# A change to a kernel

A Trainium2 kernel in raw Bass. Each change is traced through the code before it is run; then its result is given, and at the end why.

## The inputs

From the reference program:

~~~python
D_MODEL = 1024
BATCH = 1
SEQ = 1024
DEPTH = 1
HEAD_DIM = 64
ATTN_HEADS_PER_GROUP = 8
DILATED_GROUPS = ((128, 1), (512, 4), (2048, 16))
N_GROUPS = 3
ATTN_WIDTH = ATTN_HEADS_PER_GROUP * HEAD_DIM
N_ATTN_HEADS = N_GROUPS * ATTN_HEADS_PER_GROUP
QBLOCK = 128
N_BUCKETS = 32
MAX_DISTANCE = 2048
RWKV_HEADS = 8
RWKV_HEAD_SIZE = 64
RWKV_WIDTH = RWKV_HEADS * RWKV_HEAD_SIZE
DECAY_LORA = 64
AAA_LORA = 64
GN_EPS = 64e-5
RMS_EPS = 1e-6
QKV_COLS = 3 * N_GROUPS * ATTN_WIDTH
OFF_ATTN_GATE = QKV_COLS
OFF_RWKV = OFF_ATTN_GATE + ATTN_WIDTH
RWKV_SHIFT_COLS = 3 * RWKV_WIDTH + DECAY_LORA + AAA_LORA
OFF_RWKV_GATE = OFF_RWKV + RWKV_SHIFT_COLS
OFF_MERGE = OFF_RWKV_GATE + RWKV_WIDTH
IN_COLS = OFF_MERGE + 2 * D_MODEL
DEPTH_2 = 2
N_A_LAYERS = DEPTH_2 // 2
N_B_LAYERS = DEPTH_2 - N_A_LAYERS
CHUNK = 128
A_WIDTH = 2 * D_MODEL
A_GROUPS = 8
A_GROUP_CH = A_WIDTH // A_GROUPS
N_Q_HEADS = D_MODEL // HEAD_DIM
N_KV_HEADS = 4
Q_PER_KV = N_Q_HEADS // N_KV_HEADS
def setup_inputs(seed=0):
    out = dict(first_inputs(seed))
    for name, value in second_inputs(seed + 1).items():
        if name != "x":
            out[name + "_2"] = value
    return out
def setup_inputs(seed=0):
    import zlib
    import numpy as np
    out = dict(_drawn_inputs(seed))
    spreads = {}
    factors = {'rwkv_ln_b': 5.25, 'a_ln_g_2': 2.926, 'a_ln_b_2': 6.997}
    for name, (base, spread) in spreads.items():
        noise = np.random.default_rng([zlib.crc32(name.encode()), seed]).standard_normal(out[name].shape)
        drawn = base * np.exp(spread * noise) if base else spread * noise
        out[name] = __import__('jax').numpy.asarray(drawn.astype(out[name].dtype))
    for name, factor in factors.items():
        out[name] = (out[name] * factor).astype(out[name].dtype)
    return out
~~~

## The kernel

This version passes the check below. Parts that the changes do not touch are left out, as marked.

~~~python
from contextlib import ExitStack
import math
import numpy as np
import concourse.bass as bass
from concourse import mybir
F32 = mybir.dt.float32
F32R = mybir.dt.float32r
ALU = mybir.AluOpType
ACT = mybir.ActivationFunctionType
P = 128
T = 1024
D = 1024
HALF = 512
KT = D // P
PAIRS = 4
GROUPS = 3
DILATION = (1, 4, 16)
ATTN = 512
C = 64
NCH = T // C
OFF_Q, OFF_K, OFF_V = 0, 1536, 3072
OFF_ZA, OFF_R, OFF_RK, OFF_RV, OFF_LORA, OFF_ZR = 4608, 5120, 5632, 6144, 6656, 6784
# ... lines 23 to 29 stand in the diff
KB = 1024
def shape_constants():
    r = np.arange(P)
    j = r % C
    t = np.arange(C)
    ident = np.eye(P)
    blocks = (r[:, None] // C == r[None, :] // C)
    ones = np.ones((P, P))
    centre = ident - blocks / C
    strict, incl = j[:, None] < t[None, :], j[:, None] <= t[None, :]
    levels = []
    s = 1
    while s < C:
        levels.append((t[None, :] // (2 * s) == j[:, None] // (2 * s)) & (t[None, :] // s % 2 == 1) & (j[:, None] // s % 2 == 0))
        s *= 2
    ident2 = j[:, None] == t[None, :]
    causal = r[:, None] <= r[None, :]
    q, c = r[:, None], np.arange(2 * P)[None, :]
    dist = P + q - c
    far = np.where((dist >= 0) & (dist < P), dist, FAR)
    pick = [(r[:, None] % C == 32 * th + np.arange(P)[None, :] // C) for th in range(2)]
    packed = np.concatenate([np.asarray(x, np.float32) for x in (ident, blocks, ones, centre, strict, incl, *levels, ident2, causal, far, *pick)], axis=1)
    return packed
def bias_tiles(rel_bias):
    q, c = np.arange(P)[:, None], np.arange(2 * P)[None, :]
    rel = P + q - c
    tiles = np.empty((PAIRS, GROUPS, P, 2, 2 * P), rel_bias.dtype)
    for g, dil in enumerate(DILATION):
        d = np.maximum(rel, 0) * dil
        ratio = np.log(np.maximum(d, 1).astype(np.float32) / 16) / np.float32(math.log(2048 / 16))
# ... lines 60 to 64 left out
        for p in range(PAIRS):
            for hh in range(2):
                tiles[p, g, :, hh, :] = np.where(ok, rel_bias[:, 8 * g + 2 * p + hh][bucket], rel_bias.dtype.type(-FAR))
    return tiles.reshape(PAIRS * GROUPS, P, 2, 2 * P)
# ... lines 69 to 79 left out
def build(nc, d, out):
    ctx = ExitStack()
    with ctx:
        base = (nc.sbuf_base + 255) // 256 * 256
        def at(name, kb, shape, dt=F32):
            n = int(np.prod(shape[1:])) * 4
            assert kb * KB + n <= 207 * KB + 512, (name, kb, n)
            return nc.alloc_sbuf_tensor_at(name, list(shape), dt, offset=base + int(kb * KB))
# ... lines 88 to 135 left out
        st_den = at("row_den", 202, [P, 8, 66])
        pick_raw = at("pick_raw", 102, [P, 2 * P])
        pick = at("pick", 126.25, [P, 2 * P], F32R)
        rw_max = at("rows_max", 188, [34, GROUPS, HALF])
        rw_den = at("rows_den", 194, [34, GROUPS, HALF])
        rw_one = at("rows_best", 200, [34, HALF])
        weight = [at("weight_rows", 96, [P, GROUPS, HALF], F32R)] * (PAIRS - 1) + [at("weight_rows_last", 146, [P, GROUPS, HALF], F32R)]
        mixed_r = [at(f"mixed_{i}", kb, [P, T]) for i, kb in enumerate((128, 136, 132, 140))]
        negm = stat[:, 64:80]
        upw = at("lora_up", 205.5, [P, 512])
        oF = at("o_f32", 96, [P, 8, T])
        lora = at("lora", 96, [P, T])
        rT, rkT, bon = at("r_t", 100, [P, T]), at("rk_t", 104, [P, T]), at("bonus", 108, [P, T])
        AM = at("a_mats", 128, [P, 2, NCH, 3, C])
        BK = at("b_k", 152, [P, NCH, 2, C])
        vpad = at("v_padded", 160, [P, C + T + C])
        raw_of = (rT[:], rkT[:], vpad[:, C:C + T])
        reset = at("chunk_reset", 201, [P, T])
        ksq, kgain = at("k_squares", 164.5, [P, T]), at("k_gain", 168.5, [P, T])
        rkr, kmod, kka = at("r_k_products", 173, [P, T]), at("k_mod", 177, [P, T]), at("kk_a", 181, [P, T])
        logw, cum = at("log_decay", 185, [P, T]), at("cum_decay", 189, [P, T])
        aT, kk = at("a_t", 193, [P, T]), at("kk_t", 197, [P, T])
        ec = at("e_cum", 201, [P, T])
        BKt = at("bk_rows", 164.5, [P, NCH, P])
        SV = at("state_and_v", 172.5, [P, 2, 2, NCH, C])
        Tm, TT = at("inv", 188.5, [P, NCH, C]), at("inv_t", 192.5, [P, NCH, C])
        Xs = at("inv_x", 196.5, [P, NCH, C])
        AmT = at("a_level", 152, [P, 2, NCH, C])
        Aab = at("a_ab", 200.5, [P, NCH, C])
# ... lines 165 to 170 stand in the diff
        gates = at("merge_gates", 32, [P, 2 * KT, T])
        mhi, mlo = at("merged_hi", 160, [P, KT, T], F32R), at("merged_lo", 32, [P, KT, 2, T], F32R)
        y1 = at("block1_out", 96, [P, KT, T])
        xt2 = at("x_again", 128, [P, KT, T])
        nsq = at("norm_squares", 192, [P, T])
        nsum = at("norm_sum", 196, [P, T])
        nrs = at("norm_rstd", 200, [P, T])
        sq_buf = (nsq, nsum)
        h2hi, h2lo = at("h2_hi", 32, [P, KT, T], F32R), at("h2_lo", 64, [P, KT, T], F32R)
        vln = at("mlp_v", 128, [P, 8, AW])
        wsT = at("ws_t", 96, [P, 8, P])
        rowsum = at("ws_rowsum", 100, [P, 8, P])
        bsb = at("bs_rows", 104, [P, 8, P])
        wsr = at("ws_raw", 108, [P, 8, P])
        btile = at("b_tile", 112, [P, P])
        zg = at("mlp_z", 116, [P, T])
        ug = at("mlp_u", 192, [P, T])
        sg = at("mlp_s", 196, [P, T])
        vg = at("mlp_vg", 124, [P, T])
        scaled_g = at("scaled_product", 120, [P, 2, HALF])
        yhi, ylo = at("mlp_y_hi", 32, [P, 16, T], F32R), at("mlp_y_lo", 128, [P, 8, AW], F32R)
        y2 = at("block2a_out", 96, [P, KT, T])
        res = at("residual", 32, [P, KT, T])
        xnhi, xnlo = at("xn_hi", 128, [P, KT, T], F32R), at("xn_lo", 160, [P, KT, T], F32R)
        kd = at("k_dup", 96, [P, 4, T])
        vt2 = at("v_rows", 112, [P, 8, 256])
        q2 = at("q2_t", 120, [P, 2, T])
        v2T = at("v2_t", 192, [P, T])
        ys = at("swa_y", 32, [P, QP, T])
        zs2 = at("z2_silu", 64, [P, 2, T])
        neg2 = at("neg_logits2", 72, [P, 4, 256])
        pr2 = at("prob2", 76, [P, 2, 4, 256])
        pts2 = at("prob2_t", 84, [P, 4, 256])
        scaled_s = at("scaled_product2", 92, [P, 2, HALF])
        den2 = stat[:, 352:368].rearrange("p (b x) -> p b x", b=2)
        alibi = at("alibi_tile", 88, [P, 2, 2, 256])
        yshi = [at(f"swa_y_hi{i}", kb, [P, T], F32R) for i, kb in enumerate((192, 196, 96, 100, 104, 120, 108, 124))]
        yslo = at("swa_y_lo", 32, [P, QP, T], F32R)
        x3_stage, ident_r = at("x3_stage", 204, [P, HALF]), at("ident_r", 206, [P, P], F32R)
        yg = at("out_rows", 64, [P, 8, D])
        x3r = at("x3_rows", 128, [P, 8, D])
        gain_row = at("gain_row", 160, [P, D])
        whi_x, wlo_x = at("w_hi_last", 166, [P, KT, P], F32R), at("w_lo_last", 170, [P, KT, P], F32R)
        sq_junk = at("row_squares", 176, [P, HALF])
        row_sq, row_var = stat[:, 128:144], stat[:, 144:152]
        oA_d = nc.dram_tensor("attn_out_scratch", (PAIRS, P, T), F32).ap()
        x2_d = nc.dram_tensor("x2_scratch", (P, KT, T), F32).ap()
        gates_d = nc.dram_tensor("gates_scratch", (P, 2 * KT, T), F32).ap()
        x3_d = nc.dram_tensor("x3_scratch", (T, D), F32).ap()
        units = []
        def unit(name, w, rows, col, nk=KT):
            units.append((name, w[rows:rows + nk * P, col:col + P].rearrange("(k p) n -> p k n", p=P), nk))
        w_in = d["w_in"][0]
        for p in range(PAIRS):
            for g in range(GROUPS):
                for off in (OFF_Q, OFF_K, OFF_V):
                    unit("qkv", w_in, 0, off + g * ATTN + p * P)
            unit("za", w_in, 0, OFF_ZA + p * P)
        U_R = len(units)
        unit("lora", w_in, 0, OFF_LORA)
# ... lines 231 to 246 stand in the diff
            unit("ua", d["w_up_attn"][0], 0, j * P, 4)
            unit("ur", d["w_up_rwkv"][0], 0, j * P, 4)
        U_O = len(units)
        for j in range(KT):
            unit("wo", d["w_out"][0], 0, j * P)
        U_V = len(units)
        wa = d["a_w_in_2"][0]
        for i in range(16):
            unit("mv", wa, 0, AW + i * P)
        U_UZ = len(units)
        for i in range(16):
            unit("mu", wa, 0, i * P)
            unit("mz", wa, 0, 2 * AW + i * P)
        U_AO = len(units)
        for j in range(KT):
            unit("ao", d["a_w_out_2"][0], 0, j * P)
            unit("ao", d["a_w_out_2"][0], D, j * P)
        U_KV = len(units)
        for w in ("w_k_2", "w_v_2"):
            for j in range(2):
                unit("kv", d[w], 0, j * P)
        U_QZ = len(units)
        QZ = [(kind == "z", int(i)) for kind, i in ("q0", "q1", "z0", "q2", "z1", "q3", "q4", "z2", "q5", "z3", "q6", "q7", "z4", "z5", "z6", "z7")]
        for z, i in QZ:
            unit("qz", d["b_w_in_2"][0], 0, D * z + i * P)
        U_BO = len(units)
        for ch in range(2):
            for kp in range(4):
                w = d["b_w_out_2"][0][2 * P * kp:2 * P * (kp + 1), HALF * ch:HALF * ch + HALF]
                units.append(("bo", w.rearrange("(k p) n -> p k n", p=P), KT))
        U_END = len(units)
        S_SLOTS = 4 * QP + 6
        S_STEPS = 16 * len(QZ)
        step_in = [S_STEPS * s // S_SLOTS for s in range(S_SLOTS + 1)]
        ends_in = {s: [(z, i, U_QZ + j, h) for j, (z, i) in enumerate(QZ) for h in range(2) if step_in[s] < 16 * j + 8 * h + 8 <= step_in[s + 1]]
                   for s in range(S_SLOTS)}
        z_slot = {i: s for s in range(S_SLOTS) for z, i, u, h in ends_in[s] if z and h}
        gate_slot = {i: max(4 * i + 9, z_slot[i] + 1) for i in range(QP)}
        unit_q = {i: U_QZ + j for j, (z, i) in enumerate(QZ) if not z}
        x3_slot = {4 + 2 * j: j for j in range(16)}
        LOW_AFTER = {U_QZ + 5: (0,), U_QZ + 7: (1,), U_QZ + 10: (2,), U_QZ + 12: (3,), U_QZ + 15: (4,), U_QZ + 16: (5,), U_QZ + 17: (6, 7)}
        outs_before, n = [], 0
        for u in range(U_END):
            outs_before.append(n)
            n += not (U_AO <= u < U_KV and (u - U_AO) % 2 == 0 or u >= U_BO)
        BY_POOL = (True, False, True, False)
        SUMS_BEFORE = [sum(1 if b else KT for b in BY_POOL[:n]) for n in range(len(BY_POOL) + 1)]
        ADDS = KT - 2
        sq_add = {}
        for m, (u0, per) in enumerate(((U_O, 1), (U_AO, 2))):
            for k in range(1, KT - 1):
                sq_add.setdefault(min(u0 + per * k + per + 1, U_END - 1), []).append((m, k))
        def side_plan(p):
            total = 16 * (U_SIDE[p + 1] - U_SIDE[p])
            counts = {f"pre{f}": SIDE_PRE[f] * (p > 0) for f in range(4)}
            counts.update({"in": SIDE_IN, "norm": SIDE_NORM, "bonus": SIDE_BONUS if p else SIDE_BONUS + 4})
# ... lines 303 to 311 stand in the diff
                n += k
            assert n == total
            return plan
        chunk_half = (range(NCH // 2), range(NCH // 2, NCH))
        SIDE = [side_plan(p) for p in range(PAIRS)]
        quads = [(p, g, t) for p in range(PAIRS) for g in range(GROUPS) for t in range(4)]
        slot_of = {20 * p + 6 * g + 7 + t: c for c, (p, g, t) in enumerate(quads)}
        quad = [(i, i // 2, i % 2) for i in range(4)]
        pairwise = (quad[0], quad[2], quad[1], quad[3])
        v_slot = {20 * p + 6 * g + 7: 3 * p + g for p in range(PAIRS) for g in range(GROUPS)}
        A_SLOTS = 20 * PAIRS
        def slot_unit(s):
            return (s % 2, s // 2) if s < 4 else (s // 2, s % 2)
        def bank_use(u, h):
            return (h, u) if u < 2 else (u, h)
        A_END = 20 * PAIRS + 8
        LAST = PAIRS - 1
        stat_slots = {20 * p + 23 + j: [(p, j)] for p in range(LAST) for j in range(4)}
        stat_slots.update({20 * LAST + 23: [(LAST, 0), (LAST, 1)], 20 * LAST + 24: [(LAST, 2), (LAST, 3)]})
        best_slots = {20 * p + (27 if p < LAST else 25): p for p in range(PAIRS)}
        den_slots = {20 * p + (28 if p < LAST else 26): p for p in range(PAIRS)}
        weight_slots = {20 * p + (29 if p < LAST else 26): p for p in range(PAIRS)}
        low_slots = {20 * p + (30 if p < LAST else 27): p for p in range(PAIRS)}
        blend_slots = {20 * p + 31 + b: (p, b) for p in range(LAST) for b in range(6)}
        oa_slots = {20 * p + 38: p for p in range(LAST)}
        def stat_bank(p, j):
            return (MB[:], S2[:, 0:HALF], S2[:, HALF:], MB[:])[j] if p == LAST else MB[:]
        def key_blocks(g, n):
            first = n == 0 if g == 0 else (n % 2 == 0 if g == 1 else True)
            return (1,) if first else (0, 1)
# ... lines 342 to 361 left out
        def E(name):
            if name not in made:
                made[name] = sem(name)
            return made[name]
# ... lines 366 to 399 left out
        def _(pool):
# ... lines 401 to 403 left out
            for u in range(U_END):
# ... lines 405 to 413 left out
                elif 2 < u < U_END - 1:
# ... lines 415 to 433 left out
                for p in range(PAIRS - 1):
                    i = u - 2 - (U_SIDE[p + 1] - 4)
                    if 0 <= i < 3:
                        for h in range(2):
                            pool.wait_ge(g_evac[h], outs_before[u - 2] + 1)
                        for ts in parts(T - 1, 256):
                            Q(pool.tensor_tensor(raw_of[i][:, 1 + ts.start:1 + ts.stop], raw_of[i][:, 1 + ts.start:1 + ts.stop], oF[:, 5 + p, ts], ALU.add), E("mixed_next") if ts.stop == T - 1 else None)
        @block.tensor
        def _(pe):
            def gemm_step(u, h, k, hi, lo, start=True, stop_=True):
# ... lines 444 to 450 left out
                first, last = start and k == 0, stop_ and k == nk - 1
                pe.matmul(G[b][:], whi[:, s, k, :], hi(k, h), start=first, stop=False)
                pe.matmul(G[b][:], whi[:, s, k, :], lo(k, h), start=False, stop=False)
                m = pe.matmul(G[b][:], wlo[:, s, k, :], hi(k, h), start=False, stop=last)
# ... lines 455 to 564 left out
            def side(p, place):
                for i in range(*SIDE[p][place]):
                    gemm_step(U_SIDE[p] + i // 16, i // 8 % 2, i % 8, *H1)
            def spread(dst, col, done):
                for n in range(8):
                    for hh, r in enumerate(rows2):
                        m = pe.matmul(dst[r, n * P:n * P + P], stat[:, col + 2 * n + hh:col + 2 * n + hh + 1].to_broadcast([P, C]), ident, start=True, stop=True)
# ... lines 572 to 576 left out
            for p in range(PAIRS):
                pe.wait_ge(E("lora_tanh"), 1)
                pe.wait_ge(E("up_in"), 32)
                if p == 0:
                    pe.wait_ge(E("stat_in"), 4 * PAIRS)
# ... lines 582 to 592 left out
                if p == 0:
                    for b in range(6):
                        spread_weight(LAST, b)
                        gemm_step(U_SIDE[0], 0, b, *H1)
                    for b in range(6, 8):
                        gemm_step(U_SIDE[0], 0, b, *H1)
                    pe.wait_ge(E("blended"), 6 * PAIRS)
                else:
                    side(p, "in")
                pe.wait_ge(E("k_sq"), p + 1)
                head_sums(ksq, "knorm_full")
                side(p, "norm")
# ... lines 605 to 612 left out
                side(p, "bonus")
# ... lines 614 to 622 left out
                side(p, "amat0")
                for f in range(4):
# ... lines 625 to 629 left out
                    if f == 1:
                        side(p, "amat1")
                side(p, "amat2")
                pe.wait_ge(E("amat_done"), 2 * p + 1)
                products(1)
                side(p, "amat3")
                for f in range(5):
# ... lines 637 to 644 left out
                    side(p, f"rows{f}")
                pe.wait_ge(E("a_level"), 6 * p + 1)
                pe.wait_ge(E("amat_done"), 2 * p + 2)
                for hf in range(2):
# ... lines 649 to 652 left out
                    side(p, f"inv{hf}")
                for lv in range(1, 6):
                    pe.wait_ge(E("a_level"), 6 * p + lv + 1)
                    for hf in range(2):
# ... lines 657 to 661 left out
                        side(p, f"inv{4 * lv - 2 + hf}")
                    for hf in range(2):
# ... lines 664 to 671 left out
                        m.then_inc(E("inv_full"), 1)
                        side(p, f"inv{4 * lv + hf}")
                pe.wait_ge(E("vr_even"), 4 * p + 4)
                pe.wait_ge(E("vr_odd"), 5 * p + 5)
                pe.wait_ge(E("inv_sb"), 12 * p + 12)
                for c in range(NCH):
                    n = NCH * p + c
                    pe.wait_ge(E("state"), n + 1)
                    for hh, r in enumerate(rows2):
                        m = pe.matmul(PV[r, 0:C], AM[:, hh, c, 0, :], SV[:, hh, 0, c, :], start=True, stop=True)
                    m.then_inc(E("sx_full"), 1)
                    side(p, f"scan{3 * c}")
                    pe.wait_ge(E("sx_sb"), n + 1)
                    for hh, r in enumerate(rows2):
                        m = pe.matmul(MB[r, 0:C], TT[r, c, :], xs[r, :], start=True, stop=True)
                    m.then_inc(E("su_full"), 1)
                    side(p, f"scan{3 * c + 1}")
                    pe.wait_ge(E("su_even"), n + 1)
                    pe.wait_ge(E("su_odd"), n + 1)
                    if c < NCH - 1:
                        for hh, r in enumerate(rows2):
                            m = pe.matmul(PT2[r, 0:C], BKt[:, c, C * hh:C * hh + C], SV[:, hh, 1, c, :], start=True, stop=True)
                        m.then_inc(E("ss_full"), 1)
                    for hh, r in enumerate(rows2):
                        o = S2[r, c * C:c * C + C]
                        pe.matmul(o, SV[:, hh, 0, c, :], AM[:, hh, c, 2, :], start=True, stop=False)
                        m = pe.matmul(o, SV[:, hh, 1, c, :], AM[:, hh, c, 1, :], start=False, stop=True)
                    if c == NCH - 1:
                        m.then_inc(E("y_full"), 1)
# ... lines 701 to 720 stand in the diff
                    for h in range(2):
                        gemm_half(U_M + 2 * j + i, h, *src, ready=(lambda k, h: pe.wait_ge(E("low_part"), PART["o"] + 4 * i + k + 1)) if j + h == 0 else None)
            sums = [0, 0]
            def sum_tile(buf, start, stop_):
                for i in range(8):
                    m = pe.matmul(PV[:, i:i + 1], buf[:, i * P:i * P + P], ones[:, 0:1], start=start and i == 0, stop=stop_ and i == 7)
                return m
            def sum_squares(k):
                pe.wait_ge(E("sq"), KT * sums[1] + k + 1)
                sum_tile(sq_buf[k % 2], k == 0, k == KT - 1).then_inc(E("sq_used"), 1)
            def sum_product():
                pe.wait_ge(E("sq_added"), ADDS * (sums[1] // 2 + 1))
                sum_tile(sq_buf[0], True, False)
                pe.wait_ge(E("sq"), KT * (sums[1] + 1))
                sum_tile(sq_buf[1], False, True).then_inc(E("sq_used"), 1)
            def spread_rstd():
                sums[1] += 1
                pe.wait_ge(E("rstd"), sums[1])
                for i in range(8):
                    m = pe.transpose(S2[:, i * P:i * P + P], stat[:, 344 + i:345 + i].to_broadcast([P, P]), ident)
                m.then_inc(E("rstd_full"), 1)
            MG = moving(mhi, mlo[:, :, 0, :])
            for j in range(KT):
                for h in range(2):
                    gemm_half(U_O + j, h, *MG, ready=(lambda k, h: pe.wait_ge(E("low_part"), PART["m"] + k + 1)) if j == 0 and h == 0 else None)
            sum_product()
            spread_rstd()
            H2 = moving(h2hi, h2lo)
            for k in range(KT):
# ... lines 750 to 890 left out
            def bank_free(n):
                if n == 0:
                    pe.wait_ge(E("x3_sb"), 17)
                elif n < 3:
                    pe.wait_ge(E("ttr_done"), len(quads) + 4 * QP)
                elif n < 5:
                    pe.wait_ge(E("pt_done"), len(quads) + 4 * QP)
                elif n == 5:
# ... lines 899 to 901 left out
            for ch in range(2):
                for kps in ((0,), (1,), (2,), (3,)) if ch == 0 else ((0,), (1,), (2, 3)):
# ... lines 904 to 906 left out
                    for n in range(8):
# ... lines 908 to 918 left out
                        elif n == 7:
                            m.then_inc(w_used, 1)
        @block.vector
        def _(dve):
# ... lines 923 to 954 left out
            def biased(c):
# ... lines 956 to 963 left out
                for i, hh, ti in quad:
                    n = 2 * t + ti
                    lo = key_blocks(g, n)[0] * P
                    col = 32 * g + hh
                    V(v.tensor_tensor_reduce(out=negl[:, i, lo:256], in0=S2[:, i * 256 + lo:i * 256 + 256], in1=bias_t[:, gi % 2, hh, lo:256],
                                             scale=-1.0, scalar=3e38, op0=ALU.add, op1=ALU.min, accum_out=st_max[:, n, col:col + 1]),
# ... lines 970 to 1012 left out
            for s in range(A_END):
# ... lines 1014 to 1033 left out
                if s < A_SLOTS:
# ... lines 1035 to 1042 left out
                    elif r == 9:
# ... lines 1044 to 1056 left out
            def low_of_o(k):
                dve.wait_ge(E("high_part"), PART["o"] + k + 1)
                V(v.tensor_tensor(olo[:, k, :], oF[:, k, :] if k >= 4 else oA[k][:], ohi[:, k, :].bitcast(F32), ALU.subtract), E("low_part"))
            for p in range(PAIRS):
# ... lines 1061 to 1117 left out
                for f in range(4):
                    bank = (PV, MB)[f % 2][:].rearrange("p (w x c) -> p w x c", w=4, x=2)
                    dve.wait_ge(E("vr_tr"), 5 * p + f + 1)
                    for kind in range(2):
                        V(v.tensor_copy(SV[hi_, 0, kind, 4 * f:4 * f + 4, :], bank[hi_, :, 0, :]), E("vr_even") if kind else None)
# ... lines 1123 to 1130 left out
                bank = [slice(HALF * hf, HALF * hf + HALF) for hf in range(2)]
                def rows(ap, hf):
                    return ap[:, ch[hf]].rearrange("p c t -> p (c t)")
                for hf in range(2):
                    dve.wait_ge(E("inv_first"), 2 * p + hf + 1)
                    V(v.tensor_tensor(Tm[:, ch[hf]], PT2[:, bank[hf]].rearrange("p (c t) -> p c t", t=C), ident2.unsqueeze(1).to_broadcast([P, 8, C]), ALU.add), E("inv_sb"))
                for lv in range(1, 6):
                    for hf in range(2):
                        dve.wait_ge(E("invx_full"), 10 * p + 2 * lv - 1 + hf)
                        V(v.tensor_copy(rows(Xs, hf), S2[:, bank[hf]]), E("invx_sb"))
                    if lv < 5:
                        level_of(lv + 1)
                    for hf in range(2):
                        dve.wait_ge(E("inv_full"), 10 * p + 2 * lv - 1 + hf)
                        if lv < 5:
                            V(v.tensor_tensor(rows(Tm, hf), rows(Tm, hf), PT2[:, bank[hf]], ALU.add))
                        V(v.tensor_tensor(rows(TT, hf), rows(TT, hf), S2[:, bank[hf]], ALU.add), E("inv_sb"))
                V(v.memset(SV[lo_, 0, 0, 0, :], 0.0))
                V(v.memset(SV[hi_, 1, 0, 0, :], 0.0), E("state"))
                for c in range(NCH):
                    n = NCH * p + c
                    dve.wait_ge(E("sx_full"), n + 1)
                    V(v.tensor_copy(xs[:], PV[:, 0:C]), E("sx_sb"))
                    for hh, r in enumerate(rows2):
                        V(v.tensor_scalar(se[r, :], SV[r, hh, 0, c, :], e_end[r, c:c + 1], None, ALU.mult))
                    dve.wait_ge(E("su_full"), n + 1)
                    V(v.tensor_copy(SV[lo_, 0, 1, c, :], MB[lo_, 0:C]), E("su_even"))
                    if c < NCH - 1:
                        dve.wait_ge(E("ss_full"), 15 * p + c + 1)
                        for hh, r in enumerate(rows2):
# ... lines 1161 to 1167 stand in the diff
                    V(v.scalar_tensor_tensor(z[:, cs], z[:, cs], 1.0, G[h][:], ALU.add, ALU.mult), emptied(u, h))
                if p == PAIRS - 1:
                    low_of_o(0)
                dve.wait_ge(E("centred_full"), p + 1)
                dve.wait_ge(E("y_sq"), p + 1)
                V(v.tensor_scalar(yc[:], PT2[:], half_ln_w[:, one], None, ALU.mult), E("y_centred"))
                dve.wait_ge(E("var_full"), p + 1)
                V(v.tensor_scalar(stat[:, 128:144], PV[:, 0:16], 1.0 / C, GN_EPS, ALU.mult, ALU.add), E("y_var"))
                V(v.tensor_tensor(yc[:], yc[:], z, ALU.mult))
                dve.wait_ge(E("y_sd"), p + 1)
                V(v.reciprocal(stat[:, 128:144], stat[:, 128:144]), E("y_rstd"))
                V(v.scalar_tensor_tensor(bon[:], bon[:], chan["rwkv_ln_b"][:, one], z, ALU.add, ALU.mult))
                if p == PAIRS - 1:
                    low_of_o(1)
                    low_of_o(2)
                dve.wait_ge(E("y_rstd_full"), p + 1)
                V(v.tensor_tensor(yc[:], yc[:], S2[:], ALU.mult), E("y_normed"))
                V(v.scalar_tensor_tensor(z, bon[:], 0.5, yc[:], ALU.mult, ALU.add), E("pair_done"))
            for k in range(3, 8):
                low_of_o(k)
            def merged_low(j):
                dve.wait_ge(E("high_part"), PART["m"] + j + 1)
                V(v.scalar_tensor_tensor(mlo[:, j, 0, :], gates[:, 2 * j + 1, :], 0.5, mhi[:, j, :].bitcast(F32), ALU.mult, ALU.subtract), E("low_part"))
            for j in range(KT):
                u = U_M + 2 * j
                dve.wait_ge(E(f"load_{j // 2}"), 32)
                for i in range(2):
                    for h in range(2):
                        cs = slice(HALF * h, HALF * h + HALF)
                        wait_full(dve, u + i, h)
                        V(v.scalar_tensor_tensor(gates[:, 2 * j + i, cs], gates[:, 2 * j + i, cs], 1.0, G[h][:], ALU.add, ALU.mult), emptied(u + i, h))
                V(v.tensor_tensor(gates[:, 2 * j + 1, :], gates[:, 2 * j, :], gates[:, 2 * j + 1, :], ALU.add), E("merged"))
# ... lines 1200 to 1203 left out
            def rstd():
                norms[0] += 1
                col = stat[:, 344:352]
                dve.wait_ge(E("sq_used"), SUMS_BEFORE[norms[0]])
                V(v.tensor_scalar(col, PV[:, 0:8], 1.0 / D, EPS, ALU.mult, ALU.add), E("norm_var"))
                dve.wait_ge(E("norm_sd"), norms[0])
                V(v.reciprocal(col, col), E("rstd"))
                dve.wait_ge(E("nrs"), norms[0])
            half_n = [0]
            def scaled(u, h, buf):
# ... lines 1214 to 1218 left out
                V(v.tensor_tensor(buf[:, h, :], G[h][:], nrs[:, HALF * h:HALF * h + HALF], ALU.mult), emptied(u, h))
# ... lines 1220 to 1308 left out
            def biased2(c):
# ... lines 1310 to 1312 left out
                for x, hh, ti in quad:
                    lo = P if 2 * t + ti == 0 else 0
                    col = c % 2 * 4 + x
                    V(v.tensor_tensor_reduce(out=neg2[:, x, lo:256], in0=S2[:, x * 256 + lo:x * 256 + 256], in1=alibi[:, i % 2, hh, lo:256],
                                             scale=-1.0, scalar=3e38, op0=ALU.add, op1=ALU.min, accum_out=negm[:, col:col + 1]))
# ... lines 1318 to 1383 left out
        def _(act):
# ... lines 1385 to 1432 left out
            def exps(c):
# ... lines 1434 to 1437 left out
                for i, hh, ti in quad:
                    n = 2 * t + ti
                    lo = key_blocks(g, n)[0] * P
                    col = 32 * g + hh
                    A(a.activation(prob[:, i, lo:256], negl[:, i, lo:256], ACT.Exp, bias=st_max[:, n, col:col + 1], scale=-1.0, accum_out=st_den[:, n, col:col + 1]),
# ... lines 1443 to 1462 left out
            def raw_half(u, h, dst, mixed_sb, col):
                cs = slice(HALF * h, HALF * h + HALF)
                wait_full(act, u, h)
                A(a.activation(dst[:, cs], G[h][:], ACT.Copy, scale=less_mix[:, col:col + 1]))
                A(a.activation(mixed_sb[:, cs], G[h][:], ACT.Copy, scale=mix[:, col:col + 1]), emptied(u, h))
# ... lines 1468 to 1475 left out
            for s in range(A_END):
# ... lines 1477 to 1481 left out
                    exps(slot_of[s])
                for p, j in stat_slots.get(s, ()):
                    stat_rows(p, j)
                if s in best_slots:
                    weight_exp(best_slots[s])
                if s in weight_slots:
                    weight_high(weight_slots[s])
                if s < A_SLOTS:
                    u, h = slot_unit(s)
                    p, r = u // 10, u % 10
                    g, gi = r // 3, 3 * p + r // 3
                    if r == 9:
                        wait_full(act, u, h)
                        if p >= 2:
                            act.wait_ge(E("fin_done"), 2 * p - 2)
                        A(a.activation(zs[p % 2][:, HALF * h:HALF * h + HALF], G[h][:], ACT.Tanh, scale=0.5), E("z_tanh"))
                    elif r % 3 < 2:
                        v, b = bank_use(u, h)
                        wait_full(act, v, b)
                        if gi >= 2:
                            act.wait_ge(E("s_full"), 4 * (gi - 1))
                        dst = (qT, kT)[r % 3]
                        A(a.activation(perm_half(dst[:, gi % 2, :], g, h), nat_half(G[b][:], g), ACT.Copy, scale=(0.125, 1.0)[r % 3]), emptied(v, b))
                else:
                    first_half(s - A_SLOTS)
                if s == A_SLOTS + 4:
                    act.wait_ge(E("mixed"), 1)
                    A(a.activation(lora[0:64, :], lora[0:64, :], ACT.Tanh), E("lora_tanh"))
            lo_, hi_ = slice(0, 64), slice(64, 128)
# ... lines 1511 to 1524 stand in the diff
                        if i == 2:
                            act.wait_ge(E("vr_tr"), 5 * p + 5)
# ... lines 1527 to 1533 stand in the diff
                        if 16 * n > 0:
                            act.wait_ge(E("gate_out"), 16 * n)
                        A(a.activation(buf, G[h][:], ACT.Tanh, scale=0.5), emptied(u, h))
                        act.dma_start(gates_d[:, j, HALF * h:HALF * h + HALF], buf).then_inc(E("gate_out"), 16)
            act.wait_ge(E("w_low"), PAIRS)
            half_rate = -0.5 * math.exp(-0.5)
            for p in range(PAIRS):
                one = slice(p, p + 1)
                if p == 0:
                    act.wait_ge(E("mixed"), 4)
                else:
                    act.wait_ge(E("mixed_next"), 3 * p)
                A(a.activation(ksq[:], rkT[:], ACT.Square, scale=chan["rwkv_k_k"][:, one]), E("k_sq"))
                act.wait_ge(E("a_full"), p + 1)
                A(a.activation(aT[:], PT2[:], ACT.Tanh, bias=half_a0[:, one], scale=0.5), E("a_tanh"))
                A(a.activation(kgain[:], aT[:], ACT.Identity, bias=less_k_a[:, one], scale=half_k_a[:, one]), E("k_gain"))
                act.wait_ge(E("lw_full"), p + 1)
                A(a.activation(logw[:], S2[:], ACT.Tanh, bias=half_w0[:, one], scale=0.5), E("lw_tanh"))
                A(a.activation(logw[:], logw[:], ACT.Copy, bias=half_rate, scale=half_rate), E("logw"))
                A(a.activation(aT[:], aT[:], ACT.Copy, bias=0.5, scale=0.5), E("a_sig"))
                side_out(p, "in")
                if p == 0:
                    attn_out(LAST)
                act.wait_ge(E("knorm_sb"), p + 1)
                A(a.activation(stat[:, 112:128], stat[:, 112:128], ACT.Sqrt), E("k_sqrt"))
                act.wait_ge(E("cum"), p + 1)
                A(a.activation(ec[:], cum[:], ACT.Exp))
                A(a.activation(logw[:], logw[:], ACT.Exp))
                A(a.activation(cum[:], cum[:], ACT.Exp, scale=-1.0), E("exps"))
                side_out(p, "norm")
                side_out(p, "bonus")
                side_out(p, "amat0")
                for f in range(4):
                    act.wait_ge(E("bk_tr"), 4 * p + f + 1)
                    A(a.activation(BKt[:, 4 * f:4 * f + 4, :], (PV, MB)[f % 2][:].rearrange("p (n c) -> p n c", n=4), ACT.Copy), E("bk_rows"))
                    if f == 1:
                        side_out(p, "amat1")
                side_out(p, "amat2")
                side_out(p, "amat3")
                for f in range(5):
                    bank = (PV, MB)[f % 2][:].rearrange("p (w x c) -> p w x c", w=4, x=2)
                    act.wait_ge(E("vr_tr"), 5 * p + f + 1)
                    w0, w1 = 4 * f, min(4 * f + 4, 17)
                    s0 = 1 if w0 == 0 else 0
                    for kind in range(2):
                        A(a.activation(SV[lo_, 1, kind, w0 + s0 - 1:w1 - 1, :], bank[lo_, s0:w1 - w0, 1, :], ACT.Copy), E("vr_odd") if kind else None)
                for f in range(5):
                    side_out(p, f"rows{f}")
                for i in range(22):
                    side_out(p, f"inv{i}")
                if p == PAIRS - 1:
                    act.wait_ge(E("inv_sb"), 12 * PAIRS)
                    for k in range(4):
                        act.dma_start(oA[k][:], oA_d[k]).then_inc(E("oa_in"), 16)
                for c in range(NCH):
                    side_out(p, f"scan{3 * c}")
                    act.wait_ge(E("su_full"), NCH * p + c + 1)
                    A(a.activation(SV[hi_, 1, 1, c, :], MB[hi_, 0:C], ACT.Copy), E("su_odd"))
                    side_out(p, f"scan{3 * c + 1}")
                    side_out(p, f"scan{3 * c + 2}")
                act.wait_ge(E("y_full"), p + 1)
                A(a.activation(yT[:], S2[:], ACT.Copy), E("y_sb"))
                if p == PAIRS - 1:
                    act.wait_ge(E("oa_in"), 64)
                    for k in range(3):
                        A(a.activation(ohi[:, k, :], oA[k][:], ACT.Copy), E("high_part"))
                act.wait_ge(E("centred_full"), p + 1)
                A(a.activation(ysq[:], PT2[:], ACT.Square), E("y_sq"))
                load_table(ACT.Sqrt)
                act.wait_ge(E("y_var"), p + 1)
                A(a.activation(stat[:, 128:144], stat[:, 128:144], ACT.Sqrt), E("y_sd"))
# ... lines 1605 to 1612 stand in the diff
                    act.wait_ge(E("pair_done"), k - 3)
# ... lines 1614 to 1619 stand in the diff
            act.wait_ge(w_used, U_O)
            for k in range(KT):
                act.dma_start(xt2[:, k, :], d["x_columns"][k]).then_inc(E("x_again"), 16)
            sq_n = [0, 0]
            def square(src, k):
                n = sq_n[1]
                if k < 2:
                    if SUMS_BEFORE[n] > 0:
                        act.wait_ge(E("sq_used"), SUMS_BEFORE[n])
                elif BY_POOL[n]:
                    act.wait_ge(E("sq_added"), ADDS * (n // 2) + k - 1)
                else:
                    act.wait_ge(E("sq_used"), SUMS_BEFORE[n] + k - 1)
                A(a.activation(sq_buf[min(k, 1) if BY_POOL[n] else k % 2][:], src[:, k, :], ACT.Square), E("sq"))
            def root():
                sq_n[1] += 1
                act.wait_ge(E("norm_var"), sq_n[1])
                A(a.activation(stat[:, 344:352], stat[:, 344:352], ACT.Sqrt), E("norm_sd"))
                act.wait_ge(E("rstd_full"), sq_n[1])
                A(a.activation(nrs[:], S2[:], ACT.Copy), E("nrs"))
            def product_tile(u, dst, j):
                for h in range(2):
                    wait_full(act, u, h)
                    A(a.activation(dst[:, j, HALF * h:HALF * h + HALF], G[h][:], ACT.Copy), emptied(u, h))
                square(dst, j)
            for j in range(KT):
                product_tile(U_O + j, y1, j)
            root()
            g2 = gain["a_pre_g_2"]
            for k in range(KT):
# ... lines 1650 to 1718 left out
            def exps2(c):
# ... lines 1720 to 1722 left out
                for x, hh, ti in quad:
                    lo = P if 2 * t + ti == 0 else 0
                    col = c % 2 * 4 + x
                    A(a.activation(pr2[:, c % 2, x, lo:256], neg2[:, x, lo:256], ACT.Exp, bias=negm[:, col:col + 1], scale=-1.0, accum_out=den2[:, c % 2, x:x + 1]))
# ... lines 1727 to 1774 left out
_INS = ["x", "w_in", "rwkv_w_up", "rwkv_a_up", "w_up_attn", "w_up_rwkv", "w_out", "a_w_in_2", "a_w_s_2", "a_b_s_2", "a_w_out_2",
# ... lines 1776 to 1781 left out
def kernel(**inputs):
# ... lines 1783 to 1788 left out
    for name, a in launch_arrays({n: _np.asarray(x) for n, x in inputs.items()}):
        arrays[f"in_{name}"] = a
        aps[name] = nc.dram_tensor(f"in_{name}", a.shape, _mybir.dt.from_np(a.dtype), kind="ExternalInput").ap()
    out = nc.dram_tensor("out_0", (1, T, D), F32, kind="ExternalOutput").ap()
# ... lines 1793 to 1795 left out
~~~

## The check

Each version is built for the chip and then run in the instruction-level simulator with its race detector on. The run must end, and the outputs must be finite and agree with the reference within bounds. A version can fail by a data race, a semaphore race, a deadlock, NaN or inf, wrong values, a read of memory that it has not written, or a refusal by the build. The simulator fills memory that was never written with NaN and refuses most reads of bytes that still belong to an earlier tile.

## Change 1, to the kernel above

~~~diff
--- before.py
+++ after.py
@@ -23,7 +23,7 @@
 OFF_GA, OFF_GR = 7296, 8320
 AW = 2048
 QP = 8
-GATES_BEFORE, SIDE_PRE, SIDE_IN, SIDE_NORM, SIDE_BONUS, SIDE_AMAT, SIDE_ROWS, SIDE_INV = (0, 3, 7, 11, 16), (3, 2, 3, 2), 8, 4, 20, (2, 2, 2, 3), (3, 2, 2, 2, 2), 22 * (0,)
+GATES_BEFORE, SIDE_PRE, SIDE_IN, SIDE_NORM, SIDE_BONUS, SIDE_AMAT, SIDE_ROWS, SIDE_INV = (0, 3, 6, 10, 16), (3, 2, 3, 2), 8, 4, 20, (2, 2, 2, 3), (3, 2, 2, 2, 2), 22 * (0,)
 FAR = 1e30
 EPS = 1e-6
 GN_EPS = 64e-5
@@ -165,6 +165,7 @@
         xs = at("scan_x", 205, [P, C])
         se = at("scan_state", 205.25, [P, C])
         e_end = stat[:, 96:112]
+        gate_tail = at("gate_tail", 164.5, [P, HALF])
         yT, yc, ysq = at("y_t", 177, [P, T]), at("y_centred", 181, [P, T]), at("y_squares", 185, [P, T])
         oA = [at(f"attn_out{k}", kb, [P, T]) for k, kb in enumerate((152, 100, 104, 156))]
         ohi, olo = at("o_hi", 128, [P, 8, T], F32R), at("o_lo", 96, [P, 8, T], F32R)
@@ -231,16 +232,18 @@
         for off in (OFF_R, OFF_RK, OFF_RV):
             unit("rwkv", w_in, 0, off)
         merge_gates = [off + j * P for j in range(KT) for off in (OFF_GA, OFF_GR)]
-        U_SIDE = []
+        U_SIDE, SIDE_KINDS = [], []
         for p in range(PAIRS):
             U_SIDE.append(len(units))
             last = p == PAIRS - 1
-            for col in merge_gates[GATES_BEFORE[p]:GATES_BEFORE[p + 1]]:
-                unit("gate", w_in, 0, col)
-            if not last:
-                for off in (OFF_R, OFF_RK, OFF_RV):
-                    unit("rwkv", w_in, 0, off + (p + 1) * P)
-            unit("zr", w_in, 0, OFF_ZR + p * P)
+            order = [("gate", j) for j in range(GATES_BEFORE[p], GATES_BEFORE[p + 1])]
+            order += [("zr", p)] if last else [("rwkv", i) for i in range(3)] + [("zr", p)]
+            if last:
+                order[-2:] = order[:-3:-1]
+            SIDE_KINDS.append(order)
+            for kind, j in order:
+                col = {"gate": merge_gates[j] if kind == "gate" else 0, "zr": OFF_ZR + p * P, "rwkv": (OFF_R, OFF_RK, OFF_RV)[j % 3] + (p + 1) * P}[kind]
+                unit(kind, w_in, 0, col)
         U_M = len(units)
         U_SIDE.append(U_M)
         for j in range(KT):
@@ -303,9 +306,11 @@
             counts.update({f"amat{f}": SIDE_AMAT[f] for f in range(4)})
             counts.update({f"rows{f}": SIDE_ROWS[f] for f in range(5)})
             counts.update({f"inv{i}": SIDE_INV[i] for i in range(22)})
-            rest = total - sum(counts.values())
+            after = {f"tail{f}": SIDE_PRE[f] * (p == PAIRS - 1) for f in range(4)}
+            rest = total - sum(counts.values()) - sum(after.values())
             first = sorted(range(3 * NCH), key=lambda i: (i % 3 == 0, i))
             counts.update({f"scan{i}": rest // len(first) + (first.index(i) < rest % len(first)) for i in range(3 * NCH)})
+            counts.update(after)
             plan, n = {}, 0
             for place, k in counts.items():
                 plan[place] = (n, n + k)
@@ -701,20 +706,28 @@
                     side(p, f"scan{3 * c + 2}")
                 if p < PAIRS - 1:
                     side(p + 1, "pre0")
+                else:
+                    side(p, "tail0")
                 pe.wait_ge(E("y_sb"), p + 1)
                 for h in range(2):
                     m = pe.matmul(PT2[:, halves[h]], centre, yT[:, halves[h]], start=True, stop=True)
                 m.then_inc(E("centred_full"), 1)
                 if p < PAIRS - 1:
                     side(p + 1, "pre1")
+                else:
+                    side(p, "tail1")
                 pe.wait_ge(E("y_sq"), p + 1)
                 head_sums(ysq, "var_full")
                 if p < PAIRS - 1:
                     side(p + 1, "pre2")
+                else:
+                    side(p, "tail2")
                 pe.wait_ge(E("y_rstd"), p + 1)
                 spread(S2, 128, "y_rstd_full")
                 if p < PAIRS - 1:
                     side(p + 1, "pre3")
+                else:
+                    side(p, "tail3")
             OA, OR = moving(ohi[:, 0:4, :], olo[:, 0:4, :]), moving(ohi[:, 4:8, :], olo[:, 4:8, :])
             for j in range(KT):
                 for i, src in enumerate((OA, OR)):
@@ -1161,7 +1174,7 @@
                             V(v.scalar_tensor_tensor(SV[r, hh, 0, c + 1, :], PT2[r, 0:C], e_end[r, c:c + 1], se[r, :], ALU.mult, ALU.add),
                               E("state") if hh else None)
                 z = oF[:, 4 + p, :]
-                u = U_SIDE[p + 1] - 1
+                u = U_SIDE[p] + SIDE_KINDS[p].index(("zr", p))
                 for h in range(2):
                     dve.wait_ge(E("zr_tanh"), 2 * p + h + 1)
                     cs = slice(HALF * h, HALF * h + HALF)
@@ -1511,14 +1524,14 @@
             def side_out(p, place):
                 i0, i1 = SIDE[p][place]
                 for e in range(i0 // 8, i1 // 8):
-                    j, h = GATES_BEFORE[p] + e // 2, e % 2
-                    i = j - GATES_BEFORE[p + 1]
+                    (kind, j), h = SIDE_KINDS[p][e // 2], e % 2
+                    i = j
                     u = U_SIDE[p] + e // 2
-                    if u == U_SIDE[p + 1] - 1:
+                    if kind == "zr":
                         wait_full(act, u, h)
-                        act.wait_ge(E("gate_out"), 32 * GATES_BEFORE[p + 1])
+                        act.wait_ge(E("gate_out"), 32 * (GATES_BEFORE[p + 1] - (p == PAIRS - 1)))
                         A(a.activation(oF[:, 4 + p, HALF * h:HALF * h + HALF], G[h][:], ACT.Tanh, scale=0.5), E("zr_tanh"))
-                    elif i >= 0:
+                    elif kind == "rwkv":
                         act.wait_ge(E("ak_ready"), p + 1)
                         if 3 * p + i > 0:
                             act.wait_ge(E("mixed_next"), 3 * p + i)
@@ -1527,7 +1540,7 @@
                         raw_half(u, h, raw_of[i], oF[:, 5 + p, :], 4 * i + p + 1)
                     else:
                         n = 2 * j + h
-                        buf = oF[:, 4 + p if p else 7, 0:HALF]
+                        buf = gate_tail[:] if p == PAIRS - 1 and j == 2 * KT - 1 else oF[:, 4 + p if p else 7, 0:HALF]
                         wait_full(act, u, h)
                         if 3 * p > 0:
                             act.wait_ge(E("mixed_next"), 3 * p)
@@ -1605,8 +1618,11 @@
                 if p < PAIRS - 1:
                     for f in range(4):
                         side_out(p + 1, f"pre{f}")
+                else:
+                    for f in range(4):
+                        side_out(p, f"tail{f}")
             act.wait_ge(w_used, U_M)
-            for j in range(4):
+            for j in range(3):
                 act.dma_start(gates[:, 4 * j:4 * j + 4, :], gates_d[:, 4 * j:4 * j + 4, :]).then_inc(E(f"load_{j}"), 16)
             for k in range(3, 8):
                 if k - 3 > 0:
@@ -1614,6 +1630,8 @@
                 if k >= 6:
                     act.wait_ge(E("low_part"), PART["o"] + 3 * (k - 6) + 1)
                 A(a.activation(ohi[:, k, :], oF[:, k, :] if k >= 4 else oA[k][:], ACT.Copy), E("high_part"))
+            act.wait_ge(E("gate_out"), 32 * 2 * KT)
+            act.dma_start(gates[:, 12:16, :], gates_d[:, 12:16, :]).then_inc(E("load_3"), 16)
             for j in range(KT):
                 act.wait_ge(E("merged"), j + 1)
                 A(a.activation(mhi[:, j, :], gates[:, 2 * j + 1, :], ACT.Copy, scale=0.5), E("high_part"))
~~~

### Trace

1. Hunks in order.
- `GATES_BEFORE` goes from (0,3,7,11,16) to (0,3,6,10,16).
- `gate_tail` is new, at 164.5 KB, [P, 512] F32, 2 KB.
- The unit list now comes from `order`, recorded in `SIDE_KINDS`; the last pair has its final two units swapped.
- `side_plan` gains `tail0..3`, placed after the scan entries.
- PE runs `side(p, "tailN")` after the last pair's scan.
- DVE finds the `zr` unit by index; it reads G[h] and `zr_tanh`.
- ACT `side_out` dispatches by kind, changes the `gate_out` threshold, and picks `gate_tail` for gate 15.
- ACT calls `side_out` for the tails. Loads `load_0..2` stay, while `load_3` moves behind `gate_out` 512.

2. Unit order. Pair 0 has gates 0,1,2, rwkv 0,1,2, zr: 7 units. Pair 1 has gates 3,4,5 and the same four: 7. Pair 2 has gates 6..9 and four: 8. Pair 3 starts as gates 10..15, zr. `order[:-3:-1]` is the last two elements reversed, so the list ends zr, gate 15. The result is gates 10,11,12,13,14, zr, gate 15: 7 units. The column dict evaluates `(…)[j % 3]` for every kind, and that index is always 0..2, so nothing is out of range.

3. Do Pool's additions still find the rwkv units? `i = u - 2 - (U_SIDE[p + 1] - 4)` runs for p in 0..2. Pair 0 gives U_SIDE[1]-4 = U_SIDE[0]+3, which is rwkv 0; pair 2 gives U_SIDE[2]+4, also rwkv 0. They match.

4. Step plan. The fixed parts are pre 10 (p > 0), in 8, norm 4, bonus 20 (24 for pair 0), amat 9, rows 11, inv 0.
- Pair 0: 112 - 56 = 56 over 48 scan places.
- Pair 1: 112 - 62 = 50.
- Pair 2: 128 - 62 = 66.
- Pair 3: total 112, minus 62, minus tail 10, leaves 40.

The assertion `n == total` holds for all four. For pairs 0..2 the tails are empty.

5. Where do pair 3's steps fall? Scan starts at step 62. `first` lists the 32 places with i % 3 != 0, then i = 0, 3, 6, …; with rest 40, each of the first 40 gets one step. So chunks c = 0..7 carry three steps each (62..85), and c = 8..15 carry two each, at `scan{3c+1}` and `scan{3c+2}`: c=8 has 86,87; c=12 has 94,95; c=13 has 96,97; c=15 has 100,101. The tails take 102..104, 105..106, 107..109, 110..111.

6. What units are those? `gemm_step(U_SIDE[p] + i // 16, i // 8 % 2, i % 8, …)`. Steps 80..87 are zr half 0 and 88..95 zr half 1. Step 96 is unit 6, gate 15, half 0, k = 0. It is reached at c = 13, in `scan40`, not in the tail. The tail holds only 10 of the 16 steps of gate 15.

7. Is G[0] free at step 96? Side units place half h in G[h]: ACT reads zr with `G[h][:]` into `oF`, and gates likewise. The ACT read of zr ends in `E("zr_tanh")`, not in `emptied`. The bank is released only by DVE: `V(v.scalar_tensor_tensor(z[:, cs], z[:, cs], 1.0, G[h][:], ALU.add, ALU.mult), emptied(u, h))`. That statement, with `z = oF[:, 4 + p, :]`, is indented outside `for c in range(NCH)`, so DVE reaches it only after chunk 15.

8. Run DVE at c = 13, pair 3. It waits `sx_full`, copies `xs`, waits `su_full`, copies SV, then since 13 < 15 waits `ss_full` at 15*3+13+1 = 59. PE's order for c = 13 is the PV matmuls, `side(scan39)` (empty), the MB matmuls with `su_full`, `side(scan40)` = step 96, then the `su_even` and `su_odd` waits, then the PT2 matmuls with `ss_full`. Increment 59 of `ss_full` lies behind step 96 on PE.

9. Therefore, if step 96 waits for G[0] to be emptied, PE waits for DVE's zr product, DVE waits for `ss_full` 59, and PE issues that only after step 96. The cycle closes. ACT cannot break it: it does no `emptied` on zr, and at this point it only awaits chunk `su_full` and later unit fulls. DMA and Pool do not release G[0] for zr either.

10. Does `gemm_step` wait? Lines 444 to 450, which stand before the matmuls, are left out. The bookkeeping exists for it: `emptied(u, h)` on the last consumer of each side unit's half, `outs_before`, and Pool's `g_evac[h]` wait on `outs_before[u - 2] + 1`. Without such a wait, the `start=True` matmul of gate 15 would overwrite zr before DVE read it. The old order kept zr last, so the next user of G was `pre0` of the following pair, or `gemm_half` after the scan: PE had already issued all of the scan by then, and DVE could reach the product. The new order puts a user inside the scan.

11. Could step 96 pass because the count is met early? `outs_before` rises by one per unit here, so gate 15 needs zr's own evacuation of half 0. The two earlier halves' counts come from gates 10..14, one fewer. zr's increment is the missing one.

12. Remaining places. `gate_tail` spans 164.5 to 166.5 KB, under `BKt`, 164.5 to 172.5 (16*128*4 = 8 KB). BKt is last read by the c = 14 PT2 matmuls. ACT writes `gate_tail` after gate 15's half is full, step 103, issued on PE after them; the Trainium skill's TensorE page states that matmuls complete in program order. That closes.

13. The `gate_out` threshold before zr in pair 3 is 32*(16-1) = 480, met by gates 0..14, two halves of 16 each. Gate 15 half 0 has n = 30 and half 1 has n = 31; each waits 16*n, so zr causes no gap. Writing gates 10..14 through oF[:, 7] precedes zr's write there. `load_3` waits 512, all 32 stores. `mhi` at 160 KB is written after the loads that wait on those stores, so `gate_tail` is already read. These are sound.

14. Earlier pairs keep zr last, so their evacuation order is unchanged. For pair 2 the last scan steps end at 128, and `pre0` of pair 3 comes after the chunk loop; nothing blocks.

15. Forecast. The first fault is in pair 3, chunk 13: PE at step 96 needs G[0], which DVE frees only after the scan that PE is holding up. It happens on every schedule, given the usual bank wait in `gemm_step`. Should that unseen wait be missing, the result would be a race on G[0] instead, much less likely. The expected failure is a deadlock.

Verdict before the run: it deadlocks (chance of passing: 4 in 100).

### Result

The version deadlocked.

~~~text
DeadlockException: Deadlock detected!
simulate(): machine quiescent with 17 timeline(s) still parked — deadlock:
  Core 0: PE waits for ACT, ACT waits for PE.
  Core 0: PE is stuck at I-12370 (Matmult, kernel.py:457): gemm_evac0 (Sem104) is 71 and must be >= 72. ACT I-27152 (Activation, kernel.py:1549) would add 1, but comes 18 instructions after I-27126, where ACT is stuck; 101 more instructions would add t
~~~

## Trying a fix

Steps 6 to 11 found this fault. `gemm_evac0` 72 counts units 0..71, through zr; PE waits at gate 15, unit 72. ACT's line 1549 is that gate's own later read; the missing 72nd is DVE's. The cut message shows no DVE. All 16 steps belong in the tail.

~~~diff
--- before.py
+++ after.py
@@ -307,5 +307,5 @@
             counts.update({f"rows{f}": SIDE_ROWS[f] for f in range(5)})
             counts.update({f"inv{i}": SIDE_INV[i] for i in range(22)})
-            after = {f"tail{f}": SIDE_PRE[f] * (p == PAIRS - 1) for f in range(4)}
+            after = {f"tail{f}": 4 * (p == PAIRS - 1) for f in range(4)}
             rest = total - sum(counts.values()) - sum(after.values())
             first = sorted(range(3 * NCH), key=lambda i: (i % 3 == 0, i))
~~~

The scan of pair 3 now holds 34 steps, 62..95, ending with zr; the four tails hold 96..111. DVE then leaves its chunk loop and frees both halves without needing a tail step. ACT consumes the gate's halves in `tail1` and `tail3`, after its square root, so no printed wait closes a cycle. The remaining risk is a hidden overlap at `gate_tail`, or an unseen user of the activations read by these later steps. Chance of passing: 87 in 100.

The patched version passed the check.

The run confirms that moving gate 15 wholly behind the scan removes the deadlock, and the check meets no second fault; the patched version was not run on a chip. The patch cures the fault and adds no wait. It gives up the overlap of six gate steps, 96 to 101, with the scan, and the tails no longer follow `SIDE_PRE`. The message shows the bank wait itself, at the held `Matmult`; only its place in `gemm_step`'s left-out lines is inferred.

## Why change 1 failed

A side unit may enter its half's bank only after the preceding unit's consumer has emptied it, and that consumer must not need a signal that PE issues after that entry. For `zr` the emptying is the `emptied(u, h)` of the DVE product behind the chunk loop. Before the change `zr` was each pair's last unit, so its successor entered `G` only after PE had issued the scan.

A chip would hang too, since the semaphore waits themselves form the cycle; not run there.

The trace in hindsight. The forecast and its cause were right. Steps 5 to 9 decided it and hold. Recounted, the plan sums (56, 50, 66, 40), the tail ranges, the 480 threshold and the `gate_tail` span agree with the printed lines. Step 10 rested on the left-out head of `gemm_step`; the message, a held `Matmult`, settles that doubt. Step 9's statement that Pool frees nothing rests partly on left-out lines. Step 11 is wrong about where the count comes from: the 71 of the message counts units 0..70, of which gates 10..14 are only the last five. The trace named no second fault. The patched version keeps `gate_tail` and the `load_3` order, and passes.

To carry over. When units in a single-buffered bank sequence are reordered, recompute the step at which the next unit enters the bank. Check that the previous unit's consumer can empty the bank without any signal that the producer engine issues only after that step.
